# A change to a kernel

A Trainium2 kernel in raw Bass. Each change is traced through the code before it is run; then its result is given, and at the end why.

## The inputs

From the reference program:

~~~python
D_MODEL = 1024
BATCH = 1
SEQ = 512
DEPTH = 2
N_A_LAYERS = DEPTH // 2
N_B_LAYERS = DEPTH - N_A_LAYERS
MLSTM_HEADS = 8
MLSTM_QK_DIM = D_MODEL // 2 // MLSTM_HEADS
MLSTM_V_DIM = D_MODEL // MLSTM_HEADS
MLSTM_CHUNK = 64
MLSTM_SPLITS = [MLSTM_HEADS * MLSTM_QK_DIM, MLSTM_HEADS * MLSTM_QK_DIM, MLSTM_HEADS * MLSTM_V_DIM,
                MLSTM_HEADS * MLSTM_V_DIM, MLSTM_HEADS, MLSTM_HEADS]
MLSTM_IN = sum(MLSTM_SPLITS)
FOX_HEADS = 16
FOX_HEAD_DIM = D_MODEL // FOX_HEADS
FOX_BLOCK = 128
D_FF = 2816
CONV_WIDTH = 3
EPS = 1e-6
GRID_W = 64
CTX_LEN = 256
CHUNK = 128
A_GROUPS = 4
A_W = D_MODEL // 2
A_GROUP_DIM = A_W // A_GROUPS
B_HEAD_DIM = 64
B_W = D_MODEL // 2
B_HEADS = B_W // B_HEAD_DIM
WIN_H = 8
WIN_W = 16
MIX_IN = 2 * A_W + 3 * B_W
MIX_OUT = A_W + B_W
CONV_K = 31
CONV_W = D_MODEL
FFN = 4 * D_MODEL
N_EVEN = (DEPTH + 1) // 2
N_ODD = DEPTH // 2
NEG = -1e30
_drawn_inputs = setup_inputs
def setup_inputs(seed=0):
    out = dict(first_inputs(seed))
    for name, value in second_inputs(seed + 1).items():
        if name != "x":
            out[name + "_2"] = value
    return out
def setup_inputs(seed=0):
    import zlib
    import numpy as np
    out = dict(_drawn_inputs(seed))
    spreads = {}
    factors = {'ctx_2': 7.063,
     'c_ctx_2': 3.069,
     'norm_g_2': 3.366,
     'ln_v_g_2': 8.0,
     'b_sp_2': 7.914,
     'rpb_2': 64.0,
     'b_pw1_2': 35.934,
     'b_dw_2': 26.412,
     'ln_c_g_2': 41.724,
     'ln_c_b_2': 64.0,
     'b_pw2_2': 64.0}
    for name, (base, spread) in spreads.items():
        noise = np.random.default_rng([zlib.crc32(name.encode()), seed]).standard_normal(out[name].shape)
        drawn = base * np.exp(spread * noise) if base else spread * noise
        out[name] = __import__('jax').numpy.asarray(drawn.astype(out[name].dtype))
    for name, factor in factors.items():
        out[name] = (out[name] * factor).astype(out[name].dtype)
    return out
~~~

## The kernel

This version passes the check below. Parts that the changes do not touch are left out, as marked.

~~~python
from contextlib import ExitStack
import concourse.bass as bass
from concourse import mybir
ALU = mybir.AluOpType
ACT = mybir.ActivationFunctionType
AX = mybir.AxisListType
F32 = mybir.dt.float32
F32R = mybir.dt.float32r
P = 128
T = 512
TB = T // P
D = 1024
# ... lines 13 to 23 left out
GC = 256
# ... lines 25 to 43 left out
VBLOCKS = -(-VROWS // P)
# ... lines 45 to 85 left out
FILLS = ["pre0", "mlstm", "ffn0", "kv", "pre1", "fox", "ffn1", "ctx", "even", "mix", "mlp0", "odd", "conf", "mlp1"]
FILL = {name: 8 * i for i, name in enumerate(FILLS)}
NORMS = ["pre0", "post0", "ffn0", "fpost0", "kv", "post1", "ffn1", "ctx", "fpost1", "even", "mlp0",
         "odd", "conf", "mlp1", "final"]
# ... lines 90 to 92 left out
RESIDS = {"post0": 8, "fpost0": 16, "post1": 24, "fpost1": 32}
READY = {name: 8 * i for i, name in enumerate(f for f in FILLS if f not in ("mlstm", "fox", "mix", "conf", "ffn0", "ffn1", "kv", "pre0"))}
HIDDEN = {"f0": 0, "f1": 22, "s0": 44, "s1": 60}
def build(nc, a, out, consts):
    plan, chunks = linear_plan()
    with ExitStack() as ctx:
# ... lines 99 to 110 left out
        raw = at("raw", 64 * K, [P, SLOTS, KC * GC])
        w_hi = at("w_hi", 80 * K, [P, SLOTS, KC * GC], F32R)
        w_lo = at("w_lo", 96 * K, [P, SLOTS, KC * GC], F32R)
# ... lines 114 to 118 left out
        VT = at("VT", 184 * K + 512, [P, VBLOCKS * P])
        S = at("S", 188 * K, [P, 4, T])
# ... lines 121 to 132 left out
        ident = small("ident", [P, P])
# ... lines 134 to 162 left out
        gate_w = [[at(f"gw{i}_{part}", base + 2 * K * j, [P, DT, width], F32R if j else F32)
# ... lines 164 to 196 left out
        nL = [[at(f"nL{e}_{b}", where, [P, T]) for b, where in enumerate(places)]
# ... lines 198 to 207 left out
        M = ctx.enter_context(nc.psum_tensor("M", [P, 4, 512], F32))
# ... lines 209 to 212 left out
        pair_read = [sem(f"pair_read{p}") for p in range(2)]
        h_ready = sem("h_ready")
        h_hi = sem("h_hi")
        h_lo = sem("h_lo")
        n_sq = sem("n_sq")
        n_ss = sem("n_ss")
        n_sd = sem("n_sd")
        bank_done = sem("bank_done")
        bank_sum = sem("bank_sum")
        n_row = sem("n_row")
        r_t = sem("r_t")
        x_ready = sem("x_ready")
        x_dma = [sem(f"x_dma{i}") for i in range(2)]
        i_dma = sem("i_dma")
        v0_dma = sem("v0_dma")
        v_dma = sem("v_dma")
        x_turned = sem("x_turned")
        log_t = sem("log_t")
        log_c = sem("log_c")
        c_dma = sem("c_dma")
        cs_ready = sem("cs_ready")
        mod_landed = [sem(f"mod_landed{i}") for i in range(2)]
        mod_used = sem("mod_used")
        mod_s = sem("mod_s")
        mod_p = sem("mod_p")
        mod_e = sem("mod_e")
        mod_ok = sem("mod_ok")
        chain_d = sem("chain_d")
        sel_dma = [sem(f"sel_dma{i}") for i in range(2)]
        setup_p = sem("setup_p")
        setup_t = sem("setup_t")
        setup_c = sem("setup_c")
        g_dma = sem("g_dma")
        g_zero = sem("g_zero")
        g_hi = sem("g_hi")
        g_lo = sem("g_lo")
        g_mm = sem("g_mm")
        f_a = sem("f_a")
        f_d = sem("f_d")
        f_g = sem("f_g")
        f_m = sem("f_m")
        f_u = sem("f_u")
        hid_h = sem("hid_h")
        hid_l = sem("hid_l")
        root_t = sem("root_t")
        root_c = sem("root_c")
        row_a = sem("row_a")
        row_d = sem("row_d")
        row_t = sem("row_t")
        row_c = sem("row_c")
        ml = {k: sem(f"ml_{k}") for k in ("bc", "n1", "e", "s", "p", "num", "den", "ss", "z", "f", "y", "t")}
        fx = {k: sem(f"fx_{k}") for k in ("bc", "n0", "s", "m", "e", "p", "t", "pt", "o", "y")}
        na = {k: sem(f"na_{k}") for k in ("s", "m", "e", "p", "t", "pt", "o", "y")}
        (rp_dma, tb_t, tb_r, tb_b, sg_y, nv_t, nv_c, tb_e, ctx_dma, ct_t, ct_c, wsp_dma, sg_t, sg_w, sg_dg, sg_bc, sg_b, sg_v,
         sg_r, sg_n, sg_m, glu_a, cv_d, cv_s, cv_m, cv_t, cv_y, cv_w, cv_pe, cv_v, cv_a, cv_x, cv_h, fin_t, fin_m, fin_c) = [
            sem(k) for k in ("rp_dma tb_t tb_r tb_b sg_y nv_t nv_c tb_e ctx_dma ct_t ct_c wsp_dma sg_t sg_w sg_dg sg_bc sg_b "
                             "sg_v sg_r sg_n sg_m glu_a cv_d cv_s cv_m cv_t cv_y cv_w cv_pe cv_v cv_a cv_x cv_h fin_t fin_m "
                             "fin_c").split()]
        TOKENS = [(hid_l, 1), (cv_pe, 2), (cv_d, 2)]
        done = sem("done")
        block = ctx.enter_context(nc.Block())
        vt = lambda name, t: VT[:, ROW[name] + t:ROW[name] + t + 1]
        def group_of(name, g):
            return plan[name]["group"] + g
        def wait_read(eng, name, g):
            n = group_of(name, g)
            eng.wait_ge(pair_read[n % 2], n // 2 + 1)
        def wait_all_read(eng, name):
            last = plan[name]["groups"] - 1
            wait_read(eng, name, last - 1)
# ... lines 283 to 288 stand in the diff
        def fill_act(act, name, ready, shift, after, n=T, after_upper=None, tiles=range(DT)):
            if after:
                act.wait_ge(chunk_used, after)
            for t in tiles:
                if t == KC and after_upper:
                    act.wait_ge(chunk_used, after_upper)
                h_ready_wait(act, name, t)
                if shift:
                    ins = act.activation(H_hi[:, t, 0:n], S[:, t % 4, 0:n], ACT.Identity, bias=shift(t))
                else:
                    ins = act.activation(H_hi[:, t, 0:n], S[:, t % 4, 0:n], ACT.Copy)
                ins.then_inc(h_hi, 1)
        def fill_dve(dve, name, produce, shift, after, n=T, after_upper=None):
            def low(t):
                if t == KC and after_upper:
                    dve.wait_ge(chunk_used, after_upper)
                dve.wait_ge(h_hi, FILL[name] + t + 1)
                if shift:
                    ins = dve.scalar_tensor_tensor(H_lo[:, t, 0:n], S[:, t % 4, 0:n], shift(t), H_hi[:, t, 0:n],
                                                   ALU.add, ALU.subtract)
                else:
                    ins = dve.tensor_tensor(H_lo[:, t, 0:n], S[:, t % 4, 0:n], H_hi[:, t, 0:n], ALU.subtract)
                ins.then_inc(h_lo, 1)
            if after:
                dve.wait_ge(chunk_used, after)
            for t in range(DT):
                if FILL[name] + t - 3 > 0:
                    dve.wait_ge(h_lo, FILL[name] + t - 3)
                produce(t, S[:, t % 4, 0:n]).then_inc(h_ready, 1)
                if t:
                    low(t - 1)
            low(7)
        def squares_act(act, name, src, stage):
            st = plan[stage]
            first = 8 * NORM[name]
            def evacuate(i, p, g):
                if not in_last(stage, g):
                    wait_read(act, stage, g)
                for m in range(2):
                    if in_last(stage, g):
                        if m == 0:
                            act.wait_ge(bank_sum, LAST_SUMS[stage])
                        else:
                            wait_read(act, stage, g)
                    if g >= 2:
                        act.wait_ge(n_ss, first + 2 * g)
                        act.activation(tok[:, 44 + m:45 + m], eps[:, 0:1], ACT.Copy)
                    act.activation((SQ if g else SA)[:, m:m + 1, :], src[:, ds(g * 2 + m, 1), :],
                                   ACT.Square).then_inc(n_sq, 1)
            return evacuate
        def squared_banks(act, stage, name, p, g):
            for m in range(2):
                last_bank_wait(act, stage, g, m)
                act.wait_ge(n_ss, 2 * g + 8 * NORM[name])
                act.activation(tok[:, 44 + m:45 + m], eps[:, 0:1], ACT.Copy)
                act.activation(SQ[:, m:m + 1, :], G[:, 2 * p + m:2 * p + m + 1, :], ACT.Square).then_inc(n_sq, 1)
                one = act.activation(Y[:, 2 * g + m:2 * g + m + 1, :], G[:, 2 * p + m:2 * p + m + 1, :], ACT.Copy)
            one.then_inc(pair_read[p], 1)
        def squares_added(dve, link, name, g):
            first = 8 * NORM[name]
            if g in (1, 2):
                dve.wait_ge(n_sq, first + 2 * g + 2)
                added = dve.tensor_tensor(SA, SA, SQ[:], ALU.add)
                if g == 1:
                    added.then_inc(n_ss, 4)
                else:
                    link(added)
                    dve.tensor_tensor(SA[:, 0, :], SA[:, 0, :], SA[:, 1, :], ALU.add).then_inc(n_ss, 2)
        def norm_act(act, name, src, ready, blocks=TB):
            i, n = NORM[name], blocks * P
# ... lines 359 to 388 left out
        def pre_dve(dve, name, src, gain, shift, after, blocks=TB):
# ... lines 390 to 451 left out
        def ffn1_act(act, layer):
# ... lines 453 to 455 left out
            for part in range(3):
                def up(i, p, g):
                    u = g + (base + 8 * part)
                    act.wait_ge(hid_l, g + (base + 8 * part) + 1)
                    for h in range(2):
# ... lines 461 to 465 left out
                        act.activation(S[:, h, :], SQ[:, h, :], ACT.Identity, bias=VT[:, ds(t + cb, 1)],
                                       scale=VT[:, ds(t + (cw + 88), 1)]).then_inc(f_a, 1)
# ... lines 468 to 487 left out
        def ffn1_dve(dve, link, layer, spare=None):
            base = HIDDEN[f"f{layer}"]
            cw = ROW["ffn_conv_w"] + 132 * layer
            for part in range(3):
                def up(i, p, g):
                    u = g + (base + 8 * part)
                    def tap(h, j):
                        w = VT[:, ds(g + (8 * part + 22 * h + cw + 44 * j), 1)]
# ... lines 496 to 541 left out
        MOD_UNITS = [(layer, block, quarter) for layer in range(2) for block in range(12) for quarter in range(4)]
# ... lines 543 to 550 left out
        def modulation_steps(dve, link, layer):
            first = 48 * layer
            for n in range(first, first + 48):
                _, block, quarter = MOD_UNITS[n]
# ... lines 555 to 596 left out
        def mod_sums(pe, layer):
            pe.wait_ge(mod_used, 48 * layer + 48)
            for r in range(3 if layer else 4):
                if r == 3:
                    pe.wait_ge(mod_e, 1)
                for c in range(4):
                    mm = pe.matmul(M[32 * c:32 * c + 32, 1 + r % 3, :], ones[:, 0:32], mod_source(r)[:, c * T:c * T + T],
                                   start=True, stop=True, skip_group_check=True)
# ... lines 605 to 609 left out
        def mod_columns(pe, layer):
            count = 3 if layer else 4
            pe.wait_ge(mod_e, 4 * layer + count)
            for r in range(count):
                for q in range(4):
                    first = 16 * r + q
                    mm = pe.matmul(M[:, 3, first:first + 13:4], mod_source(r)[:, q * P:q * P + P], ident[:, 0:P:32],
                                   start=(r == 0 and q == 0), stop=(r == count - 1 and q == 3), skip_group_check=True)
            mm.then_inc(mod_s, 1)
        def mod_first(dve, link, layer):
# ... lines 620 to 623 left out
            if layer == 0:
                link(dve.tensor_tensor(cmod[:], M[:, 3, 48:64], VT[:, b:b + 16], ALU.add))
                link(dve.scalar_tensor_tensor(cgain[:], cmod[:, 8:16], 1.0, VT[:, gr:gr + 8], ALU.add, ALU.mult))
            link(dve.tensor_tensor(mod[:, 0:16], M[:, 3, 0:16], VT[:, b:b + 16], ALU.add))
            dve.scalar_tensor_tensor(gain1[:], mod[:, 8:16], 1.0, VT[:, gr:gr + 8], ALU.add,
                                     ALU.mult).then_inc(mod_ok, 1)
        def mod_rest(dve, link, layer):
# ... lines 631 to 635 left out
            link(dve.tensor_tensor(mod[:, 16:48], M[:, 3, 16:48], VT[:, b + 16:b + 48], ALU.add))
            if layer == 1:
                link(dve.tensor_tensor(gb[:], mod[:, 16:24], VT[:, ROW["b_pw2_2"]:ROW["b_pw2_2"] + 8], ALU.mult))
            dve.scalar_tensor_tensor(gain2[:], mod[:, 32:40], 1.0, VT[:, gr + 8:gr + 16], ALU.add,
# ... lines 640 to 644 left out
        def mlstm_pe(pe, linear, linear_units, gate_rows, from_h, squares_behind):
            h0 = from_h("pre0")
            mode = {"q": "F", "k": "F", "v": "T", "o": "T"}
            def row_turns():
                pe.wait_ge(row_c, 2)
                for q, r in enumerate((4, 2)):
                    for b in range(TB):
                        mm = pe.transpose(M[:, 3, (q * TB + b) * 8:(q * TB + b) * 8 + 8],
                                          mrows[0:8, r, b * P:b * P + P], ident[0:8, 0:8])
                mm.then_inc(row_t, 1)
            def row(h):
                if h:
                    pe.wait_ge(ml["p"], 4 * h - 1)
                pe.matmul(M[:, 0, :], ident[0:8, h:h + 1].to_broadcast([8, P]), root[0:8, :], start=True,
                          stop=True).then_inc(ml["bc"], 1)
            def score(h, s, bank, col):
                hs = slice(HP * (h % 2), HP * (h % 2) + HP)
                return pe.matmul(M[:, bank, col:col + T - s * P], mK[hs, h // 2, s * P:s * P + P],
                                 mQ[hs, h // 2, s * P:T], start=(col == 0), stop=True, skip_group_check=True)
            def values(h):
# ... lines 665 to 668 left out
                for b in range(TB):
                    for s in range(b + 1):
                        mm = pe.matmul(M[:, 2 + b // 2, (b % 2) * (P + 1):(b % 2 + 1) * (P + 1)],
                                       m_part(h, s)[:, (b - s) * P:(b - s) * P + P], mV[:, s, h, :],
                                       start=(b % 2 == 0 and s == 0), stop=(b % 2 == 1 and s == b),
                                       skip_group_check=True)
                mm.then_inc(ml["num"], 1)
            def turn(t, bank):
                pe.wait_ge(ml["y"], t + 1)
                for b in range(TB):
                    mm = pe.transpose(bank[:, b * P:b * P + P], o_tm[:, b, t * P:t * P + P], ident[:])
# ... lines 680 to 688 left out
            for name in MIX_FIRST[1:]:
                units = linear_units(name, H_hi, H_lo, mode[name[2]], need=h0)
                if name == "m_k0":
# ... lines 692 to 694 left out
                    for b in range(TB):
                        mm = pe.transpose(M[:, 1, b:b + 1], log_row[0:1, b * P:b * P + P], ident[0:1, 0:1])
# ... lines 697 to 740 left out
            linear("m_out", H_hi, H_lo, need=out_need, behind=squares_behind("post0"))
        def mlstm_act(act):
            def evacuations(name):
                g = int(name[3])
                if name[2] == "q":
                    def out(i, p, _):
                        act.activation(two(mQ, g), G[:, 2 * p:2 * p + 2, :], ACT.Copy,
                                       scale=0.125).then_inc(pair_read[p], 1)
                elif name[2] == "k":
                    def out(i, p, _):
                        act.activation(two(mK, g), G[:, 2 * p:2 * p + 2, :], ACT.Copy).then_inc(pair_read[p], 1)
                elif name[2] == "v":
                    def out(i, p, _):
# ... lines 754 to 761 left out
                else:
                    def out(i, p, _):
                        for b in range(TB):
                            one = act.activation(o_tm[:, b, g * GC:g * GC + GC], tokens_out(p)[:, b], ACT.Sigmoid,
# ... lines 766 to 816 left out
            for h in range(8):
                if h < 5:
                    next(work)
                else:
                    for _ in range((3, 2, 0)[h - 5]):
# ... lines 822 to 845 left out
        def mlstm_dve(dve, link, spare):
# ... lines 847 to 861 left out
            link(dve.tensor_tensor(cs[:], cs[:], VT[:, ROW["c_2"]:ROW["c_2"] + 16], ALU.mult))
# ... lines 863 to 957 left out
        def fox_pe(pe, linear, linear_units, from_h, squares_behind):
# ... lines 959 to 969 left out
            def turn(n, e):
# ... lines 971 to 974 left out
                for s in range(b + 1):
                    place = s if e == 0 else b - s
                    mm = pe.transpose(M[:, 2, place * P:place * P + P], probs(e, b)[:, s * P:s * P + P], ident[:])
                mm.then_inc(fx["t"], 1)
            def values(q):
# ... lines 980 to 983 left out
                for s in range(TB):
                    for e in range(2):
                        h = 2 * q + e
                        mm = pe.matmul(M[HP * e:HP * e + HP, 3, s * P:T], xV[:, s, HP * h:HP * h + HP], key_probs(e, s),
                                       start=(s == 0), stop=(s == TB - 1), skip_group_check=True)
# ... lines 989 to 1014 left out
            outs = linear_units("x_out", H_hi, H_lo, need=from_h("fox"), behind=squares_behind("post1"), every=1)
# ... lines 1016 to 1043 left out
        def fox_act(act):
# ... lines 1045 to 1047 left out
            def evacuations(name):
                g = int(name[3])
                if name[2] == "q":
                    def out(i, p, _):
# ... lines 1052 to 1055 left out
                else:
                    def out(i, p, _):
# ... lines 1058 to 1108 left out
            for n in range(FOX_STEPS):
# ... lines 1110 to 1118 left out
                for _ in range(evacuated_by(n - 1, 3) - taken):
# ... lines 1120 to 1124 left out
                for t in {26: (0, 1), 27: (2, 3), 28: (4,), 29: (5,)}.get(n, ()):
# ... lines 1126 to 1133 left out
        def fox_dve(dve, link):
# ... lines 1135 to 1152 left out
            dve.tensor_copy(sel_x[:], ident[0:16, 0:16])
# ... lines 1154 to 1220 left out
            for n in range(FOX_STEPS):
# ... lines 1222 to 1232 left out
                for _ in range(evacuated_by(n - 2, 2) - taken):
# ... lines 1234 to 1237 left out
                for t in {27: (0, 1), 28: (2, 3), 29: (4,), 30: (5,)}.get(n, ()):
# ... lines 1239 to 1244 left out
        def second_loads(sp, load_stage, cols, pairs):
# ... lines 1246 to 1251 left out
            for g in range(2):
                for k, first in (("q", 1024), ("k", 1536)):
                    load_stage(f"n_{k}{g}", cols(w_in, first + GC * g))
# ... lines 1255 to 1269 left out
        def bias_rows_pe(pe):
            pe.wait_ge(rp_dma, 64)
            pe.transpose(M[:, 2, 0:120], rp[:], ident[0:120, 0:120]).then_inc(tb_t, 1)
        def bias_pe(pe):
            pe.wait_ge(tb_r, 8)
            wait_all_read(pe, "c_v")
            for u in range(10):
# ... lines 1277 to 1280 left out
                for c in range(8):
                    for a in range(2):
                        mm = pe.matmul(G[HP * a:HP * a + HP, u % 4, HP * c:HP * c + HP],
                                       sel[:, u // 2 % 2, HP * (8 * (u % 2) + c):HP * (8 * (u % 2) + c) + HP],
                                       rm[:, a, :, :].rearrange("p h r -> p (h r)"), start=(c == 0), stop=(c == 7),
                                       skip_group_check=True)
# ... lines 1287 to 1297 left out
        def gating_turns(pe):
            pe.wait_ge(wsp_dma, 16)
            for g in range(4):
                mm = pe.transpose(M[:, 2, g * P:g * P + P], S[:, 0, g * P:g * P + P], ident[:])
# ... lines 1302 to 1305 left out
        def gating_sums(pe):
            pe.wait_ge(sg_n, 1)
            pe.wait_ge(nv_c, 2)
            for g in range(4):
                for b in range(TB):
                    mm = pe.matmul(M[:, g, b * P:b * P + P], g_tm[:, b, g * P:g * P + P], S[:, 1, g * P:g * P + P],
                                   start=(b == 0), stop=(b == 3), skip_group_check=True)
                mm.then_inc(sg_m, 1)
        def gating_stats(dve, link):
            dve.tensor_tensor(Dg[:], ident4, VT[:, ROW["b_sp_2"]:ROW["b_sp_2"] + 4].unsqueeze(2).to_broadcast(
# ... lines 1316 to 1351 left out
        def near_pe(pe, linear, linear_units, from_h, squares_behind):
            even = from_h("even")
            def scores(n):
# ... lines 1355 to 1361 left out
                for e in range(2):
                    hs = slice(HP * e, HP * e + HP)
                    pe.matmul(M[:, e, NEAR_CTX[b]:NEAR_CTX[b] + CTX], nQ[hs, q, b * P:b * P + P], cK[hs, q, :], start=True,
                              stop=False, skip_group_check=True)
                for e in range(2):
                    hs = slice(HP * e, HP * e + HP)
                    mm = pe.matmul(M[:, e, slice(*NEAR_LOCAL[b])], nQ[hs, q, b * P:b * P + P], nK[hs, q, first:end],
                                   start=False, stop=True, skip_group_check=True)
                mm.then_inc(na["s"], 1)
            def turn(n, e):
# ... lines 1372 to 1375 left out
                for s in range(4):
                    col = (s + 2 * (b == 0)) % 4 * P
                    mm = pe.transpose(M[:, 2, s * P:s * P + P], nL[e][b][:, col:col + P], ident[:])
                mm.then_inc(na["t"], 1)
            def values(q):
# ... lines 1381 to 1383 left out
                def add(value, block, s, first, end, start=False, stop=False):
                    for e in range(2):
                        h = 2 * q + e
                        mm = pe.matmul(M[HP * e:HP * e + HP, 3, first:end], value[:, block, HP * h:HP * h + HP],
                                       nPT[e][:, s, first:end], start=start, stop=stop, skip_group_check=True)
# ... lines 1389 to 1403 left out
            for g in range(2):
                wait_read(pe, "n_v", g)
                for b in range(TB):
                    for m in range(2):
                        col = GC * (b % 2) + P * m
                        mm = pe.transpose(M[:, 2 * g + b // 2, col:col + P], nVF[:, 2 * g + m, b * P:b * P + P], ident[:])
# ... lines 1410 to 1424 left out
            outs = linear_units("n_out", H_hi, H_lo, need=from_h("mix"), behind=squares_behind("mlp0"), every=1)
            for n in range(NEAR_STEPS):
# ... lines 1427 to 1435 left out
                for _ in range(NEAR_UNITS[n] - 1):
# ... lines 1437 to 1450 left out
        def near_act(act):
            def evacuations(name):
                g = int(name[3])
                def out(i, p, _):
# ... lines 1455 to 1492 left out
            plain(act, "n_g", lambda g: g_tm[:, :, ds(g * GC, GC)], tokens_out, ACT.Gelu_apprx_tanh)
# ... lines 1494 to 1504 left out
            for g in range(2):
                act.wait_ge(nv_t, g + 1)
                act.activation(nV[:, :, g * GC:g * GC + GC],
# ... lines 1508 to 1514 left out
            for n in range(NEAR_STEPS):
# ... lines 1516 to 1521 left out
                for _ in range(near_by(n - 1, 3) - taken):
# ... lines 1523 to 1527 left out
                for t in {8: (0, 1), 9: (2, 3), 10: (4,), 13: (5,)}.get(n, ()):
# ... lines 1529 to 1535 left out
        def near_dve(dve, link):
# ... lines 1537 to 1576 left out
            for n in range(NEAR_STEPS):
# ... lines 1578 to 1585 left out
                for _ in range(near_by(n - 2, 2) - taken):
# ... lines 1587 to 1590 left out
                for t in {9: (0, 1), 10: (2, 3), 11: (4,), 14: (5,)}.get(n, ()):
# ... lines 1592 to 1620 left out
                    act.activation(two(hid_hi, g), S[:, 2:4, :], ACT.Copy).then_inc(hid_h, 1)
                groups(act, f"s{layer}_up{part}", split_hi, up)
                if part == 3:
                    act.preload_act_table_set(LN_EXP)
                    if layer == 0:
                        mod_rows(act, 1, range(3))
                groups(act, f"s{layer}_down{part}", split_hi,
                       squares_act(act, then, X, f"s{layer}_down3") if part == 3 else None)
        def ffn2_dve(dve, link, layer):
            modulation = modulation_steps(dve, link, 1) if layer == 0 else iter(())
            def spare(j):
                next(modulation, None)
            for part in range(4):
                base = HIDDEN[f"s{layer}"] + 4 * part
                def up(i, p, g):
                    wait_read(dve, f"s{layer}_up{part}", g)
                    dve.tensor_tensor(S[:, 2:4, :], S[:, 0:2, :], S[:, 0:2, :], ALU.mult).then_inc(f_m, 1)
                    dve.wait_ge(hid_h, g + (base + 1))
                    dve.tensor_tensor(two(hid_lo, g), S[:, 2:4, :], two(hid_hi, g), ALU.subtract).then_inc(hid_l, 1)
                groups(dve, f"s{layer}_up{part}", split_lo, up, spare)
                if layer == 0 and part == 3:
                    finish(modulation)
                    mod_first(dve, link, 1)
                add_to_x(dve, link, f"s{layer}_down{part}", mods[layer], 40,
                         f"s{layer}_down{part - 1}" if part else ("n_out", "p_2")[layer], spare,
                         ("odd", "final")[layer] if part == 3 else None)
        def second_pe(pe, linear, linear_units, norm, from_h, squares_behind):
            linear("c_k", H_hi, H_lo, need=from_h("ctx"), n=CTX)
            bias_rows_pe(pe)
            linear("c_v", H_hi, H_lo, "T", need=from_h("ctx"), n=CTX)
            norm("even")
            bias_pe(pe)
            pe.wait_ge(tb_e, 10)
            near_pe(pe, linear, linear_units, from_h, squares_behind)
            def ffn2(layer, then):
                for part in range(4):
                    base = HIDDEN[f"s{layer}"] + 4 * part
                    linear(f"s{layer}_up{part}", H_hi, H_lo, need=from_h(f"mlp{layer}"))
                    down = linear_units(f"s{layer}_down{part}", hid_hi, hid_lo,
                                        need=lambda t, base=base: pe.wait_ge(hid_l, base + t // 2 + 2),
                                        behind=squares_behind(then) if part == 3 else None)
                    if layer == 0 and part == 3:
                        mod_sums(pe, 1)
                        next(down)
                        next(down)
                        mod_columns(pe, 1)
                    finish(down)
            ffn2(0, "odd")
            def taps(g, p):
                if g == 1:
                    pe.wait_ge(mod_ok, 4)
                pe.wait_ge(cv_w, 2 * g + 2)
                wait_read(pe, "p_1", g)
                pe.wait_ge(cv_x, 2 * g + 4)
                pe.wait_ge(cv_d, g + 1)
                low, high = slice(0, HP), slice(HP, P)
                for j in range(HALF_TAPS):
                    here, there = V_TAPS + j, V_TAPS + HALF_TAPS + j
                    for hs, bank in ((low, 2 * p), (high, 2 * p + 1)):
                        pe.matmul(M[hs, bank, :], tap_diag[hs, p, j, :], yp[hs, p, here:here + T], start=(j == 0),
                                  stop=(j == HALF_TAPS - 1), skip_group_check=True)
                    for hs, other, bank in ((low, high, 2 * p), (high, low, 2 * p + 1)):
                        mm = pe.matmul(M[other, bank, :], tap_diag[hs, p, HALF_TAPS + j, :],
                                       yp_turned[hs, p, there:there + T], start=(j == 0), stop=(j == HALF_TAPS - 1),
                                       skip_group_check=True)
                mm.then_inc(cv_pe, 1)
            linear("p_1", H_hi, H_lo, need=from_h("odd"), behind=taps)
            wait_read(pe, "p_1", DT - 2)
            for t in range(DT):
                pe.wait_ge(cv_d, t + 3)
# ... lines 1691 to 1696 stand in the diff
                pe.wait_ge(fin_t, t + 1)
                if t >= 4:
                    pe.wait_ge(fin_c, t - 3)
                for b in range(TB):
                    mm = pe.transpose(G[:, t % 4, b * P:b * P + P], S[:, t % 4, b * P:b * P + P], ident[:])
                mm.then_inc(fin_m, 1)
        def second_act(act):
            plain(act, "c_k", lambda g: two(cK, g), lambda p: G[:, 2 * p:2 * p + 2, 0:CTX])
            bias_rows_act(act)
            plain(act, "c_v", lambda g: cV[:, :, ds(g * GC, GC)],
                  lambda p: G[:, 2 * p, :].rearrange("p (b n) -> p b n", b=2))
            act.wait_ge(x_ready, RESIDS["fpost1"] + 8)
            norm_act(act, "even", X, lambda t: None)
            act.wait_ge(chunk_used, used_after("c_v"))
            for t in range(DT):
                fill_act(act, "even", None, lambda t: mods[0][:, t:t + 1], None, T, None, (t,))
                for u in ((t,) if t < 6 else (2 * t - 6, 2 * t - 5)):
                    bias_act(act, u)
            near_act(act)
            groups(act, "n_out", split_hi, squares_act(act, "mlp0", X, "n_out"))
            norm_act(act, "mlp0", None, None)
            fill_act(act, "mlp0", None, lambda t: mods[0][:, 24 + t:25 + t], used_after("n_out"))
            held(act, "n_out", split_hi)
            ffn2_act(act, 0, "odd")
            norm_act(act, "odd", None, None)
            act.wait_ge(mod_ok, 3)
            fill_act(act, "odd", None, lambda t: mods[1][:, t:t + 1], used_after("s0_up3"))
            held(act, "s0_down3", split_hi)
            def glu(i, p, g):
                act.wait_ge(pair_read[p], first_use("p_1", g))
                act.activation(S[:, p, :], G[:, 2 * p + 1, :], ACT.Sigmoid,
                               bias=VT[:, ds(g + (ROW["b_pw1_2"] + 8), 1)]).then_inc(glu_a, 1)
                wait_read(act, "p_1", g)
                act.wait_ge(cv_pe, g + 1)
                for to, hs in ((slice(HP, P), slice(0, HP)), (slice(0, HP), slice(HP, P))):
                    act.activation(yp_turned[to, p, PAD:PAD + T], yp[hs, p, PAD:PAD + T], ACT.Copy).then_inc(cv_x, 1)
            turned_taps = ROW["w_dw_2"] + 8 * (V_TAPS + HALF_TAPS)
            for to, hs in ((slice(HP, P), slice(0, HP)), (slice(0, HP), slice(HP, P))):
                act.activation(taps_turned[to, :], VT[hs, turned_taps:turned_taps + 8 * HALF_TAPS],
                               ACT.Copy).then_inc(cv_x, 1)
            groups(act, "p_1", split_hi, glu)
            act.preload_act_table_set(LN_EXP)
            norm_act(act, "conf", Y, lambda t: act.wait_ge(cv_m, t + 1))
            for t in range(DT):
                act.wait_ge(cv_t, t + 1)
                act.activation(Y[:, t, :], S[:, t % 4, :], ACT.Silu, bias=vt("ln_c_b_2", t)).then_inc(cv_y, 1)
                if t:
                    split_one(act, t - 1)
            split_one(act, 7)
            act.preload_act_table_set(LN_EXP)
            groups(act, "p_2", split_hi, squares_act(act, "mlp1", X, "p_2"))
            norm_act(act, "mlp1", None, None)
            act.wait_ge(mod_ok, 4)
            fill_act(act, "mlp1", None, lambda t: mods[1][:, 24 + t:25 + t], used_after("p_2"))
            held(act, "p_2", split_hi)
            ffn2_act(act, 1, "final")
            norm_act(act, "final", None, None)
            for t in range(DT):
                act.wait_ge(fin_m, t + 1)
                act.activation(x_tm[:, :, t * P:t * P + P], G[:, t % 4, :].rearrange("p (b n) -> p b n", b=4),
                               ACT.Copy).then_inc(fin_c, 1)
        def split_one(act, t):
            act.wait_ge(cv_y, t + 1)
            act.activation(H_hi[:, t, :], Y[:, t, :], ACT.Copy).then_inc(h_hi, 1)
        tokens_out = lambda p: G[:, 2 * p:2 * p + 2, :].rearrange("p a (b n) -> p (a b) n", b=2)
        def plain(act, name, dst, src=None, func=ACT.Copy, scale=1.0, then=None):
            def evacuate(i, p, g):
                if in_last(name, g):
                    squared_banks(act, name, {"m_out": "post0", "x_out": "post1"}[name], p, g)
                    return
# ... lines 1767 to 1771 left out
        def second_dve(dve, link):
# ... lines 1773 to 1776 left out
            add_to_x(dve, link, "n_out", mods[0], 16, norm="mlp0")
            pre_dve(dve, "mlp0", X, lambda t: gain2[:, t:t + 1], lambda t: mods[0][:, 24 + t:25 + t],
# ... lines 1779 to 1785 left out
            pre_dve(dve, "odd", X, lambda t: gain1[:, t:t + 1], lambda t: mods[1][:, t:t + 1], used_after("s0_up3"))
# ... lines 1787 to 1796 left out
            def glu(i, p, g):
                dve.wait_ge(glu_a, g + 1)
                dve.wait_ge(cv_pe, g + 1)
                dve.scalar_tensor_tensor(yp[:, p:p + 1, PAD:PAD + T], G[:, 2 * p:2 * p + 1, :],
                                         VT[:, ds(g + ROW["b_pw1_2"], 1)], S[:, p:p + 1, :], ALU.add,
# ... lines 1802 to 1804 left out
                tap = lambda j: VT[:, ds(g + (ROW["w_dw_2"] + 8 * j), 1)]
                link.post(dve.tensor_scalar(y, yp[:, p:p + 1, 0:T], tap(0), VT[:, ds(g + ROW["b_dw_2"], 1)],
# ... lines 1807 to 1830 left out
            row = norm_dve(dve, "conf")
            def low(t):
                dve.wait_ge(h_hi, FILL["conf"] + t + 1)
# ... lines 1834 to 1843 left out
            add_to_x(dve, link, "p_2", mods[1], 16, norm="mlp1")
            pre_dve(dve, "mlp1", X, lambda t: gain2[:, t:t + 1], lambda t: mods[1][:, 24 + t:25 + t], used_after("p_2"))
            held(dve, "p_2", split_lo)
            ffn2_dve(dve, link, 1)
            row = norm_dve(dve, "final")
# ... lines 1849 to 1861 left out
        def _(sp):
# ... lines 1863 to 1881 left out
            def cols(w, first):
                wv = w.rearrange("(k p) n -> p k n", p=P)
                return lambda g: wv[:, :, ds(g * GC + first, GC)]
# ... lines 1885 to 1889 left out
            for name in MIX_STAGES:
                load_stage(name, cols(w_in, mix_column[name[2]] + GC * int(name[3])))
# ... lines 1892 to 1913 left out
            for name in FOX_STAGES:
                load_stage(name, cols(a["fox_w_qg"][0], {"q": 0, "g": 1024}[name[2]] + GC * int(name[3])))
# ... lines 1916 to 1919 left out
        def _(pool):
# ... lines 1921 to 1926 left out
            taps = VT[:, ROW["w_dw_2"]:ROW["w_dw_2"] + 8 * CONV_K].rearrange("p (j t) -> p j t", t=8)
            turned = taps_turned[:].rearrange("p (j t) -> p j t", t=8)
            pool.tensor_tensor(half_ident[:], ident[:, 0:HP], ident[:, HP:P], ALU.add).then_inc(cv_h, 1)
# ... lines 1930 to 1939 left out
                                   turned[:, :, t:t + 1].to_broadcast([P, HALF_TAPS, HP]),
                                   ALU.mult).then_inc(cv_w, 1)
        @block.tensor
        def _(pe):
            def linear_units(name, hi, lo, mode="F", need=None, n=T, behind=None, every=2):
                st = plan[name]
                for g in range(st["groups"]):
                    gg = group_of(name, g)
                    p = gg % 2
                    if first_use(name, g):
                        pe.wait_ge(pair_read[p], first_use(name, g))
                    for j in range(2):
                        c = 2 * p + j
                        pe.wait_ge(lo_done, 2 * gg + j + 5)
                        nk = min(KC, st["ktiles"] - KC * j)
                        wh = w_hi[:, c, :].rearrange("p (k n) -> p k n", k=KC)
                        wl = w_lo[:, c, :].rearrange("p (k n) -> p k n", k=KC)
                        if mode == "F":
                            apart = j == 1 and in_last(name, g)
                            for step in range(2 * nk):
                                k, m = (step % nk, step // nk) if apart else (step // 2, step % 2)
                                t = KC * j + k
                                if g == 0 and m == 0:
                                    need(t)
                                ms = slice(m * P, m * P + P)
                                for q, (lw, rh) in enumerate(((wh, hi), (wh, lo), (wl, hi))):
                                    mm = pe.matmul(G[:, 2 * p + m, 0:n], lw[:, k, ms], rh[:, t, 0:n],
                                                   start=(t == 0 and q == 0),
                                                   stop=(t == st["ktiles"] - 1 and q == 2),
                                                   skip_group_check=True)
                                if apart and step == nk - 1:
                                    mm.then_inc(bank_done, 1)
                                if m == 1 and (k + 1) % every == 0 and k < nk - 1:
                                    yield
                        else:
                            for b in range(n // P):
                                bs = slice(b * P, b * P + P)
                                for k in range(nk):
                                    t = KC * j + k
                                    if g == 0 and b == 0:
                                        need(t)
                                    for q, (lh, rw) in enumerate(((hi, wh), (lo, wh), (hi, wl))):
                                        mm = pe.matmul(G[:, 2 * p + b // 2, (b % 2) * GC:(b % 2) * GC + GC],
                                                       lh[:, t, bs], rw[:, k, :],
                                                       start=(t == 0 and q == 0 and b % 2 == 0),
                                                       stop=(t == st["ktiles"] - 1 and q == 2 and b % 2 == 1),
                                                       skip_group_check=True)
                                if b == 1 and n > CTX:
                                    yield
                        mm.then_inc(chunk_used, 1)
                        if behind and j == 0 and in_last(name, g):
                            behind(g - 1, (g - 1) % 2)
                        yield
                    if behind and g and not in_last(name, g):
                        behind(g - 1, (g - 1) % 2)
                if behind:
                    behind(st["groups"] - 1, (st["groups"] - 1) % 2)
            def linear(name, hi, lo, mode="F", need=None, n=T, behind=None):
                finish(linear_units(name, hi, lo, mode, need, n, behind))
            def from_h(fill):
                return lambda t: pe.wait_ge(h_lo, FILL[fill] + t + 1)
            def squares_behind(name):
                first = 8 * NORM[name]
                def behind(g, p):
                    if g < 3:
                        return
                    pe.wait_ge(n_ss, first + 6)
                    pe.wait_ge(n_sd, NORM[name])
                    pe.matmul(M[:, 0, :], ones[:], SA[:, 0, :], start=True, stop=False, skip_group_check=True)
                    for m in range(2):
# ... lines 2010 to 2015 stand in the diff
                    if between:
                        between(t)
                    norm_tiles(name, (t,), blocks)
            def norm_tiles(name, tiles, blocks=TB, squares=SQ):
                i = NORM[name]
                for t in tiles:
                    pe.wait_ge(n_sq, 8 * i + t + 1)
                    if t == 0 and i:
                        pe.wait_ge(n_sd, i)
                    pe.matmul(M[:, 0, 0:blocks * P], ones[:], squares[:, t % 2, 0:blocks * P], start=(t == 0),
                              stop=(t == 7)).then_inc(n_ss, 1)
            def gate_rows(n, width, t):
                for q, (lw, rh) in enumerate(((1, H_hi), (1, H_lo), (2, H_hi))):
                    mm = pe.matmul(M[0:width, 2, :], gate_w[n][lw][:, t, :], rh[:, t, :], start=(t == 0 and q == 0),
                                   stop=(t == 7 and q == 2), skip_group_check=True)
                if t == 7:
                    mm.then_inc(g_mm, 1)
            def x_turn(t):
                if t % 4 == 0:
                    pe.wait_ge(x_dma[t // 4], 16)
                if t >= 4:
                    pe.wait_ge(x_ready, t - 3)
                for b in range(TB):
                    mm = pe.transpose(x_bank(t)[:, b * P:b * P + P], x_tm[:, b, t * P:t * P + P], ident[:])
                mm.then_inc(x_turned, 1)
            def pre_need(t):
                if t < 4:
                    x_turn(t + 4)
                pe.wait_ge(h_lo, FILL["pre0"] + t + 1)
                if t == 0:
                    pe.wait_ge(g_lo, 1)
                gate_rows(0, 40, t)
            pe.wait_ge(i_dma, 16)
            pe.wait_ge(v0_dma, 16 * len(FIRST_VECTORS))
            pe.transpose(G[:, 0, 0:P], v_rows[:, 0, :], ident[:]).then_inc(setup_t, 1)
            for t in range(4):
                x_turn(t)
            pe.wait_ge(chunk_used, 4)
            first = linear_units("m_q0", H_hi, H_lo, need=pre_need)
            next(first)
            next(first)
            pe.wait_ge(v_dma, 16 * len(OTHER_VECTORS))
            pe.wait_ge(x_ready, 8)
            for r in range(1, VBLOCKS):
                bank, col = 1 + 2 * ((r - 1) // 4), (r - 1) % 4 * P
                mm = pe.transpose(M[:, bank, col:col + P], v_rows[:, r, :], ident[:])
            mm.then_inc(setup_t, 1)
            finish(first)
            pe.wait_ge(n_ss, 7)
            pe.matmul(M[:, 0, :], ones[:], SA[:, 0, :], start=True, stop=True).then_inc(n_ss, 1)
            mlstm_pe(pe, linear, linear_units, gate_rows, from_h, squares_behind)
            def ctx_turns(g, p):
                pe.wait_ge(ctx_dma, 16)
                for t in (2 * g, 2 * g + 1):
                    if t >= 2:
                        pe.wait_ge(ct_c, t - 1)
                    for b in range(2):
                        mm = pe.transpose(M[:, 2 + t % 2, b * P:b * P + P], ctx_tm[:, b, t * P:t * P + P], ident[:])
                    mm.then_inc(ct_t, 1)
            def ctx_squares(g, p):
                if g < 4:
                    norm_tiles("ctx", (2 * g, 2 * g + 1), 2, ct_sq)
            def ffn1(layer):
                base = HIDDEN[f"f{layer}"]
                for part in range(3):
                    summed = set()
                    def need(t):
                        if part == 0 and t not in summed:
                            summed.add(t)
                            norm_tiles(f"ffn{layer}", (t,))
# ... lines 2086 to 2097 left out
            for _ in range(4):
# ... lines 2099 to 2102 left out
            for b in range(TB):
                mm = pe.transpose(M[:, 1, b:b + 1], root[0:1, b * P:b * P + P], ident[0:1, 0:1])
# ... lines 2105 to 2113 left out
        def _(act):
            act.dma_start(ident[:], consts["ident"]).then_inc(i_dma, 16)
# ... lines 2116 to 2120 left out
            act.activation(VT[:, 0:P], G[:, 0, 0:P], ACT.Copy).then_inc(setup_c, 1)
            act.wait_ge(setup_c, 1)
            for t in range(DT):
# ... lines 2124 to 2132 left out
                else:
                    for chunk in {1: (1,), 3: (2,), 5: (3,)}.get(t, ()):
                        split_hi(act, chunk)
            act.wait_ge(setup_t, 2)
            act.activation(VT[:, P:5 * P], M[:, 1, :], ACT.Copy)
            act.activation(VT[:, 5 * P:VBLOCKS * P], M[:, 3, 0:(VBLOCKS - 5) * P], ACT.Copy).then_inc(setup_c, 1)
# ... lines 2139 to 2143 left out
            act.activation(cs[:], VT[:, ROW["c_2"]:ROW["c_2"] + 16], ACT.Exp, scale=-1.0).then_inc(cs_ready, 1)
            mlstm_act(act)
            act.preload_act_table_set(LN_EXP)
            plain(act, "m_out", lambda g: two(Y, g), then=squares_act(act, "post0", Y, "m_out"))
            norm_act(act, "post0", None, None)
            unscaled_act(act, "ffn0", "post0", ffn_weight(0), used_after("m_out"))
# ... lines 2150 to 2159 left out
            def kv_values_out(i, p, g):
                act.wait_ge(root_c, 1)
                for b in range(TB):
                    one = act.activation(xV[:, b, g * GC:g * GC + GC], tokens_out(p)[:, b], ACT.Copy,
# ... lines 2164 to 2172 left out
            plain(act, "x_out", lambda g: two(Y, g), then=squares_act(act, "post1", Y, "x_out"))
            norm_act(act, "post1", None, None)
            unscaled_act(act, "ffn1", "post1", ffn_weight(1), used_after("x_out"))
# ... lines 2176 to 2180 left out
        def _(dve):
# ... lines 2182 to 2216 left out
            groups(dve, "m_out", split_lo, lambda i, p, g: squares_added(dve, link, "post0", g), spare)
            residual_dve(dve, "post0", lambda t: vt("norm_mix_post", t),
# ... lines 2219 to 2241 left out
            groups(dve, "x_out", split_lo, lambda i, p, g: squares_added(dve, link, "post1", g))
            residual_dve(dve, "post1", lambda t: vt("norm_mix_post", 8 + t),
# ... lines 2244 to 2253 left out
def finish(steps):
    for _ in steps:
# ... lines 2256 to 2258 left out
        self.engine, self.semaphore, self.n = engine, semaphore, 0
# ... lines 2260 to 2268 left out
_NAMES = ["x"] + [n for n, _ in VECTORS] + [
# ... lines 2270 to 2272 left out
def shape_constants():
# ... lines 2274 to 2286 left out
    return {"ident": np.eye(P, dtype=np.float32), "mask": mask, "mask_t": np.ascontiguousarray(mask.T),
# ... lines 2288 to 2305 left out
~~~

## The check

Each version is built for the chip and then run in the instruction-level simulator with its race detector on. The run must end, and the outputs must be finite and agree with the reference within bounds. A version can fail by a data race, a semaphore race, a deadlock, NaN or inf, wrong values, a read of memory that it has not written, or a refusal by the build. The simulator fills memory that was never written with NaN and refuses most reads of bytes that still belong to an earlier tile.

## Change 1, to the kernel above

~~~diff
--- before.py
+++ after.py
@@ -283,6 +283,10 @@
             wait_read(eng, name, last)
         first_use = lambda name, g: group_of(name, g) // 2
         used_after = lambda name: 4 + 2 * group_of(name, plan[name]["groups"])
+        WARM = {"post0": 8, "post1": 8, "mlp0": 8, "odd": 8, "mlp1": 8, "final": 4, "conf": 10}
+        def keep_warm(pe, name):
+            for _ in range(WARM.get(name, 0)):
+                pe.matmul(M[:, 3, 0:GC], ident[:], VT[:, 0:GC], start=True, stop=True, skip_group_check=True)
         ident4 = ident[:].unsqueeze(1).to_broadcast([P, TB, P])
         def h_ready_wait(eng, name, t):
             eng.wait_ge(h_ready, READY[name] + t + 1)
@@ -1691,6 +1695,7 @@
                 mm = pe.matmul(G[:, 0, :], ones[:], Y[:, t, :], start=(t == 0), stop=(t == 7))
             mm.then_inc(cv_s, 1)
             norm("conf")
+            keep_warm(pe, "conf")
             linear("p_2", H_hi, H_lo, need=from_h("conf"), behind=squares_behind("mlp1"))
             ffn2(1, "final")
             for t in range(DT):
@@ -2010,6 +2015,7 @@
                         pe.wait_ge(n_sq, first + 7 + m)
                         pe.matmul(M[:, 0, :], ones[:], SQ[:, m, :], start=False, stop=(m == 1),
                                   skip_group_check=True).then_inc(n_ss, 1)
+                    keep_warm(pe, name)
                 return behind
             def norm(name, blocks=TB, between=None):
                 for t in range(DT):
~~~

### Trace

1. Hunks in order.
 - Hunk 1 adds `WARM` and `keep_warm`. Each call for a name in `WARM` issues 4 to 10 matmuls `M[:, 3, 0:GC]`, that is PSUM bank 3 of `M`, columns 0..255, all partitions. Operands are `ident[:]` and `VT[:, 0:GC]`. It has no wait and no increment.
 - Hunk 2 calls it for "conf" (10 matmuls) after `norm("conf")`.
 - Hunk 3 calls it at the end of `behind` in `squares_behind(name)`, after the `n_ss` increments. The names passed that are in `WARM` are post0, post1, mlp0, odd, mlp1 and final.

2. Operand legality. `ident` is `[P, P]` and serves elsewhere as the rhs of `mod_columns` and as the stationary side of `row`. `VT` is an SBUF tensor with 128 partitions. The product is 128x256, 1 KiB of fp32, inside a 2 KiB bank. TensorE may read both operands and write PSUM. Closed.

3. Who writes `VT` columns 0..255 before the first call? `act.activation(VT[:, 0:P], G[:, 0, 0:P], ACT.Copy).then_inc(setup_c, 1)` writes 0..127. `act.activation(VT[:, P:5 * P], M[:, 1, :], ACT.Copy)` writes 128..639, before a further `setup_c` increment. The first call, post0, follows all of mlstm. There, `pe.wait_ge(n_sq, first + 7 + m)` waits for ACT work issued long after those writes. Initialized and ordered, so closed.

4. Hunk 3 at post0. Earlier bank 3 users are `row_turns` and `values` (`M[:, 2 + b // 2, ...]`, banks 2 and 3). Are their readers done? `linear("m_out", ..., need=out_need, ...)` consumes hidden states derived from those values. The definition of `out_need` is left out, but m_out cannot be computed before the last head's numerators have been read. No open reader appears in the printed lines.

5. Post1 and mlp0. `fox_pe` values and `near_pe` values both write bank 3. Their outputs feed x_out and n_out, which wait through `from_h("fox")` and `from_h("mix")`. Their warming comes after the fourth group of those stages, so these readers precede it.

6. Odd. `ffn2(0, "odd")`, part 3, issues `mod_sums(pe, 1)`, two `next(down)`, then `mod_columns(pe, 1)`, then `finish(down)`. `mod_columns` with count 3 writes `M[:, 3, first:first + 13:4]` for r = 0..2 and q = 0..3, so columns 0..47 of bank 3, and increments `mod_s`. Within `finish(down)`, group 3 reaches `behind`, whose final act is now 8 matmuls into bank 3, columns 0..255. Have columns 0..47 been consumed by then?

7. Consumers: `mod_first` reads `M[:, 3, 0:16]`; `mod_rest` reads `M[:, 3, 16:48]` into `mod[:, 16:48]`. In `ffn2_dve`, layer 0 part 3 calls `mod_first(dve, link, 1)` and then `add_to_x(..., "odd")`. `mod_rest` is not in that function, whose lines are printed; the call lies in left-out lines. `pe.wait_ge(n_ss, first + 6)` takes an increment from the DVE during that `add_to_x`, issued after `mod_first`. So columns 0..15 are covered by a DVE increment later than their read.

8. Is columns 16..47's read covered? For layer 1, `mod_rest` needs the sums of `mod_columns(pe, 1)` and belongs after `mod_first`, hence after `ffn2_dve(…, 0)` on the DVE queue. The last PE waits before the warming are `n_ss` first+6, `n_sd`, and `n_sq` first+7 and first+8. All concern squares made during `add_to_x`; none is an increment after `mod_rest`. ACT separates `mod_ok` 3 (odd fill) from `mod_ok` 4 (mlp1 fill). The existing protection is in `taps`: `if g == 1: pe.wait_ge(mod_ok, 4)`, and g = 1 has p = 1, writing banks 2 and 3. That wait comes in p_1, after the odd warming. Nothing orders the 8 matmuls with the DVE read.

9. Effect. `start=True` replaces columns 16..47 with `VT` values. If they land first, `mod[:, 16:48]`, `gb` and `gain2` are wrong and finite; if they overlap, TensorE and VectorE touch one bank and quadrant, which the Trainium skill's PSUM page calls a collision. Either way the pair is unordered.

10. Conf, mlp1 and final. Bank 3 was last used by taps; the `cv_d, t + 3` waits come in the loop before `norm("conf")`. By then `mod_ok` 4 has also been waited for. No later open reader is printed. The warming adds no increments, so no semaphore count or deadlock changes.

11. Forecast: the odd warming writes bank 3 while layer 1's `mod_rest` read is pending with no wait between them. The race detector meets that before the output comparison, so a data race is expected; wrong values are the consequence behind it. The exact place of the `mod_rest` call is left out, but the `taps` wait shows where its completion is enforced.

Verdict before the run: it fails with a data race (chance of passing: 5 in 100).

### Result

The version failed with a data race.

~~~text
PsumBankConflict: PSUM bank conflict (core 0): DVE READ(M) and the earlier PE WRITE(M) both use PSUM bank 7, partitions 0-31, and nothing orders them: the earlier instruction is PE instruction #9176 and engine DVE is only synchronized with PE instructions through #9168.
Prior Instruction I-11902 :  PE Matmult out=[dt.float32@M_set+1536:[[2048, 128], [1, 256]]] in=[dt.float32@VT_61_set:[[896, 128], [1, 256]], dt.float32@ident_65_set:[[128, 128], [1, 128]]] start_tensor_calc=True stop_tensor_calc=True tile_size=(128, 128) tile_position=(0, 0) 
Current Instruction I-22052 : DVE TensorTensor wait:S[mod_ok]>=3 out=[dt.float32@mod1_83_set+16:[[48, 128], [1, 32]]] in=[dt.float32@M_set+1552:[[2048, 128], [1, 32]], dt.float32@VT_61_set+836:[[896, 128], [1, 32]]] op=AluOpType.add  update:S[chain_d]++1
~~~

## Trying a fix

Step 8 found this. PE #9176 is the last of the eight odd warming matmuls into `M[:, 3, 0:GC]`, reported as bank 7; the DVE add waiting for `mod_ok` 3 is `mod_rest` reading 16..47. Moving only odd to bank 2 keeps those columns.

~~~diff
--- before.py
+++ after.py
@@ -287,5 +287,6 @@
         def keep_warm(pe, name):
             for _ in range(WARM.get(name, 0)):
-                pe.matmul(M[:, 3, 0:GC], ident[:], VT[:, 0:GC], start=True, stop=True, skip_group_check=True)
+                pe.matmul(M[:, 2 if name == "odd" else 3, 0:GC], ident[:], VT[:, 0:GC], start=True, stop=True,
+                          skip_group_check=True)
         ident4 = ident[:].unsqueeze(1).to_broadcast([P, TB, P])
         def h_ready_wait(eng, name, t):
~~~

Bank 2 last held the layer 1 row sums; `mod_columns` waits for `mod_e` 7, after ACT has read them. Its next printed writer is `taps` at g = 1, later on the PE queue. No wait or count changes, so no deadlock is added. The remaining risk is a later conflict of conf, mlp1 or final with a left-out reader of bank 3, which the first stop could have hidden. Chance of passing: 88 in 100.

The patched version passed the check.

The run confirms that a bank 2 batch for odd clears the conflict, and that the conf, mlp1 and final batches on bank 3 hid none. It was not run on a chip. The patch cures the fault: the eight matmuls keep their place, no wait is added, and nothing is given up. That ACT has read bank 2 by `mod_e` 7 rests on the left-out body of `mod_rows`. No other printed place needs mending.

## Why change 1 failed

The rule comes from the message and the Trainium skill's PSUM page: two engines that use one bank and quadrant need an order between them. Before the change, the next printed bank 3 writer was `taps` at g = 1, behind `pe.wait_ge(mod_ok, 4)`. A chip could be harmed, by lost columns or by a collision (not run).

The trace in hindsight. Step 8 decided it: it found no wait between the odd warming and the pending read, and the run of the patched version bears that out.

Step 8 errs in "All concern squares made during `add_to_x`": `n_sd` is waited for at `NORM[name]`, a count of norms. It does not order the read either, so the finding stands.

Step 4 rested on the left-out `out_need`, and step 7 on left-out `add_to_x` lines. The place of the `mod_rest` read, left open in steps 7 and 11, is narrowed by the message's wait on `mod_ok`, which puts it after `mod_first`. Step 4's list of earlier bank 3 users is short: the printed setup transposes of `v_rows` write `M[:, 3, ...]` too, and neither it nor step 5 weighs the layer 0 `mod_columns`, whose call is left out. The passing run shows no conflict at those call sites, where the patched version still uses bank 3.

To carry over. When dummy matmuls are added to keep TensorE warm, list for every call site which PSUM bank still holds results another engine has yet to read, and find the wait that covers the last such read, not only the first.
